# A change to a kernel

A Trainium2 kernel in Tile. Each change is traced through the code before it is run; then its result is given, and at the end why.

## The inputs

From the reference program:

~~~python
D_MODEL = 2048
BATCH = 1
SEQ = 256
DEPTH = 1
DEC_BATCH = 1
DEC_SEQ = 64
PAST_LEN = 128
CHUNK = 64
Q_BLOCK = 128
EPS = 1e-6
NEG = -1e30
N_BRANCH = 4
BRANCH_W = D_MODEL // 4
HEAD_D = 64
H_A = BRANCH_W // HEAD_D
H_B = BRANCH_W // HEAD_D
N_PREV_CHUNKS = 8
B_REACH = N_PREV_CHUNKS * CHUNK
REL_CLIP = 256
H_C = BRANCH_W // (2 * HEAD_D)
T5_BUCKETS = 32
T5_MAX_DIST = 512
H_D = BRANCH_W // HEAD_D
MLA_NOPE = 64
MLA_ROPE = 32
MLA_V = 64
Q_LORA = 3 * D_MODEL // 16
KV_LORA = D_MODEL // 16
ROPE_THETA = 10000.0
MLA_SCALE = (MLA_NOPE + MLA_ROPE) ** -0.5
IN_WIDTHS = (3 * BRANCH_W, 3 * BRANCH_W, 3 * BRANCH_W, Q_LORA + KV_LORA + MLA_ROPE,
             N_BRANCH * BRANCH_W, N_BRANCH * D_MODEL)
D_IN = sum(IN_WIDTHS)
SPLIT_POINTS = tuple(int(c) for c in np.cumsum(IN_WIDTHS)[:-1])
kernel_name = 'hybrid_streaming_encoder_step'
_first_inputs = setup_inputs
_narrow_inputs = setup_inputs
~~~

The reference program's inputs, by name, type and shape:

~~~text
x_prompt: float32 [1, 256, 2048]
x_sample: float32 [1, 64, 2048]
cache_sb_k: float32 [1, 1, 128, 8, 64]
cache_sb_v: float32 [1, 1, 128, 8, 64]
cache_band_k: float32 [1, 1, 128, 8, 64]
cache_band_v: float32 [1, 1, 128, 8, 64]
cache_diff_k: float32 [1, 1, 128, 4, 2, 64]
cache_diff_v: float32 [1, 1, 128, 4, 128]
cache_mla_ckv: float32 [1, 1, 128, 128]
cache_mla_krope: float32 [1, 1, 128, 32]
norm_pre: float32 [1, 2048]
norm_post: float32 [1, 2048]
w_in: float32 [1, 2048, 15392]
band_bias: float32 [1, 513, 8]
t5_table: float32 [32, 4]
diff_lambda: float32 [1, 4, 64]
diff_subln: float32 [1, 128]
mla_q_norm: float32 [1, 384]
mla_w_q_up: float32 [1, 384, 768]
mla_kv_norm: float32 [1, 128]
mla_w_kv_up: float32 [1, 128, 1024]
w_branch: float32 [1, 4, 512, 2048]
w_out: float32 [1, 2048, 2048]
~~~

## The kernel

This version passes the check below. Parts that the changes do not touch are left out, as marked.

~~~python
import math
from contextlib import ExitStack
import numpy as np
import concourse.bass as bass
import concourse.tile as tile
from concourse import mybir
from concourse._compat import with_exitstack
F32 = mybir.dt.float32
F32R = mybir.dt.float32r
AF = mybir.ActivationFunctionType
OP = mybir.AluOpType
AX = mybir.AxisListType
D = 2048
KC = D // 128
SP = 256
SS = 64
T = SP + SS
PAST = 128
EPS = 1e-6
NEG = -1e30
DIN = 15392
COL_A, COL_B, COL_C, COL_D, COL_G, COL_M = 0, 1536, 3072, 4608, 5152, 7200
MLA_SCALE = 96.0 ** -0.5
LAM_INIT = 0.8 - 0.6 * math.exp(-0.0)
NCP = 128
C_TRI, C_MD, C_MS, C_CS, C_OH = 0, 128, 256, 384, 704
NCE = 1088
def make_consts():
# ... lines 29 to 48 left out
    ce[bucket, C_OH + np.arange(384)] = 1.0
    return cp, ce
@with_exitstack
def hybrid_streaming_kernel(ctx, tc, ins, outs):
    nc = tc.nc
    ctx.enter_context(tc.manual_schedule())
    PSUM = bass.MemoryType.PSUM
    def flat(ap, spec):
        return ap.rearrange(spec)
    x_p = flat(ins["x_prompt"], "b s d -> (b s) d")
    x_s = flat(ins["x_sample"], "b s d -> (b s) d")
    w_in = flat(ins["w_in"], "l d e -> (l d) e")
    w_out = flat(ins["w_out"], "l d e -> (l d) e")
# ... lines 62 to 67 left out
    def rows(ap):
        names = "l b s" + "".join(" d%d" % i for i in range(len(ap.shape) - 3))
        tail = " ".join("d%d" % i for i in range(len(ap.shape) - 3))
        return ap.rearrange(f"{names} -> (l b s) ({tail})")
    O = {k: v if len(v.shape) == 2 else rows(v) for k, v in outs.items() if k not in ("xp", "xs")}
    CKT = {"A": ins["sb_k_t"], "B": ins["band_k_t"], "C": ins["diff_k_t"]}
    CV = {"A": rows(ins["cache_sb_v"]), "B": rows(ins["cache_band_v"]), "C": rows(ins["cache_diff_v"])}
    OUTK = {"A": "o_sb_k_t", "B": "o_band_k_t", "C": "o_diff_k_t"}
    OUTV = {"A": ("sb_v_p", "sb_v_s"), "B": ("band_v_p", "band_v_s"), "C": ("diff_v_p", "diff_v_s")}
    cpool = ctx.enter_context(tc.tile_pool(name="cpool", bufs=1))
    wpool = ctx.enter_context(tc.tile_pool(name="wpool", bufs=1))
    xpool = ctx.enter_context(tc.tile_pool(name="xpool", bufs=1))
    sgpool = ctx.enter_context(tc.tile_pool(name="sgpool", bufs=1))
    dpool = ctx.enter_context(tc.tile_pool(name="dpool", bufs=1, space=bass.MemoryType.DRAM))
    psm = ctx.enter_context(tc.tile_pool(name="psm", bufs=2, space=PSUM))
    psa = ctx.enter_context(tc.tile_pool(name="psa", bufs=4, space=PSUM))
    def att():
        return psa.tile([128, 512], F32, name="att", tag="att", bufs=4)
    ppool_ctx = ExitStack()
    ppool = ppool_ctx.enter_context(tc.tile_pool(name="ppool", bufs=1))
    xt = ppool.tile([128, 3, D], F32, name="xt")
    xf = ppool.tile([128, KC, T], F32, name="xf")
    ident = cpool.tile([128, NCP], F32, name="ident")
    npre = cpool.tile([128, KC], F32, name="npre")
    nc.scalar.dma_start(npre, ins["norm_pre"].rearrange("l (k p) -> p (l k)", p=128))
    nc.scalar.dma_start(ident, ins["cp"])
    def load_x(a, b):
        nc.sync.dma_start(xf[:, a:b, :], ins["x_t"][a * 128:b * 128, :].rearrange("(k p) t -> p k t", p=128))
    npost = cpool.tile([128, KC], F32, name="npost")
    nc.scalar.dma_start(npost, ins["norm_post"].rearrange("l (k p) -> p (l k)", p=128))
    eps = cpool.tile([128, 1], F32, name="eps")
    nc.gpsimd.memset(eps, EPS)
    ones = cpool.tile([128, 128], F32, name="ones")
    nc.gpsimd.memset(ones, 1.0)
    xhi = xpool.tile([128, KC, T], F32R, name="xhi", tag="xhi")
    xlo = xpool.tile([128, KC, T], F32R, name="xlo", tag="xlo")
    gate = xpool.tile([128, 4, 4, T], F32, name="gate", tag="gate")
    rstat = cpool.tile([128, 8], F32, name="rstat")
    rbc = cpool.tile([128, 2, T], F32, name="rbc")
    def rb(n, i=0, rows=slice(0, 128), cols=slice(0, T)):
        w = cols.stop - cols.start
        r = rbc[rows, i:i + 1, cols]
        return r if n == 1 else r.to_broadcast([rows.stop - rows.start, n, w])
    def scaled(out, ps, n, i=0, rows=slice(0, 128), cols=slice(0, T)):
        nc.vector.tensor_tensor(out, ps, rb(n, i, rows, cols), op=OP.mult)
    NRAW, NHL = 4, 3
    units = []
    def std_unit(src, kn, cols, mm, post=None):
        units.append(dict(src=src, kn=kn, cols=cols, mm=mm, post=post))
    def emit_load(u, parts=((0, 1),)):
        kn, c = u["kn"], u["cols"]
        if "raw" not in u:
            u["raw"] = wpool.tile([128, 1024], F32, name="raw", tag="raw", bufs=NRAW)
        raw = u["raw"][:, :kn * c].rearrange("p (k c) -> p k c", k=kn)
        src = u["src"].rearrange("(k p) c -> p k c", p=128)
        for a, b in parts:
            k0, k1 = (0, kn) if (a, b) == (0, 1) else (a, b)
            nc.sync.dma_start(raw[:, k0:k1, :], src[:, k0:k1, :])
    def split_part(u, k0, k1):
        a, b = k0 * u["cols"], k1 * u["cols"]
        if "hi" not in u:
            u["hi"] = wpool.tile([128, 1024], F32R, name="whi", tag="whi", bufs=NHL)
            u["lo"] = wpool.tile([128, 1024], F32R, name="wlo", tag="wlo", bufs=NHL)
        h, l, raw = u["hi"][:, a:b], u["lo"][:, a:b], u["raw"][:, a:b]
        nc.scalar.activation(h, raw, AF.Copy)
        nc.vector.tensor_tensor(l, raw, h.bitcast(F32), op=OP.subtract)
    def emit_split(u):
        n = u["kn"] * u["cols"]
        hi = wpool.tile([128, 1024], F32R, name="whi", tag="whi", bufs=NHL)
        raw = u["raw"][:, :n]
        if u.get("pack"):
            hl = hi.rearrange("p (k o c) -> p k o c", o=2, c=u["cols"])
            raw = raw.rearrange("p (k c) -> p k c", c=u["cols"])
            nc.scalar.activation(hl[:, :, 0, :], raw, AF.Copy)
            nc.vector.tensor_tensor(hl[:, :, 1, :], raw, hl[:, :, 0, :].bitcast(F32), op=OP.subtract)
            u["hi"] = hi
            return
        lo = wpool.tile([128, 1024], F32R, name="wlo", tag="wlo", bufs=NHL)
        h, l = hi[:, :n], lo[:, :n]
        if u.get("perm"):
            raw = raw.rearrange("p (h t c) -> p t h c", t=2, c=64)
            h = h.rearrange("p (t h c) -> p t h c", t=2, c=64)
            l = l.rearrange("p (t h c) -> p t h c", t=2, c=64)
        nc.scalar.activation(h, raw, AF.Copy)
        nc.vector.tensor_tensor(l, raw, h.bitcast(F32), op=OP.subtract)
        u["hi"], u["lo"] = hi, lo
    def mm3(out, wh, wl, xh, xl, first, last):
        nc.tensor.matmul(out, wh, xh, start=first, stop=False)
        nc.tensor.matmul(out, wh, xl, start=False, stop=False)
        nc.tensor.matmul(out, wl, xh, start=False, stop=last)
    def group(wsrc, r0, c0, KN, xh, xl, post, x0=0, pers=4):
        box = {}
        def mk(j):
            def mm(u):
                if j == 0:
                    box["ps"] = psm.tile([128, 2, 512], F32, name="pm", tag="pm", bufs=2)
                ps = box["ps"]
                h = u["hi"][:, :pers * 256].rearrange("p (k c) -> p k c", c=256)
                l = u["lo"][:, :pers * 256].rearrange("p (k c) -> p k c", c=256)
                for kk in range(pers):
                    k = j * pers + kk
                    for m in range(2):
                        mm3(ps[:, m, :T], h[:, kk, m * 128:(m + 1) * 128], l[:, kk, m * 128:(m + 1) * 128],
                            xh()[:, x0 + k, :], xl()[:, x0 + k, :], k == 0, k == KN - 1)
            return mm
        for j in range(KN // pers):
            last = j == KN // pers - 1
            std_unit(wsrc[r0 + j * pers * 128:r0 + (j + 1) * pers * 128, c0:c0 + 256], pers, 256, mk(j),
                     (lambda: post(box["ps"])) if last else None)
    XH, XL = (lambda: xhi), (lambda: xlo)
    def win(c0, post):
        group(w_in, 0, c0, KC, XH, XL, post)
    later = []
    MAXH, STEPS = 2, 1
    slot = [0]
    def step(gens, active=None, steps=None):
        n = 0
        for g in list(gens if active is None else gens[:active]):
            if g[1] > slot[0] or (steps and n == steps):
                continue
            n += 1
            try:
                w = next(g[0])
                g[1] = slot[0] + (w or 1)
            except StopIteration:
                gens.remove(g)
    class Queue(list):
        def append(self, g):
            super().append([g, 0])
    light, heavy = Queue(), Queue()
    def defer(fn, n=2):
        later.append([slot[0] + n, fn])
    def run_background():
        for e in list(later):
            if e[0] <= slot[0]:
                later.remove(e)
                e[1]()
        step(light)
        step(heavy, 1 if slot[0] <= M["last_q"] else MAXH, STEPS)
    R = {}
    p1_ctx = ExitStack()
    def open_phase1():
        p1 = p1_ctx.enter_context(tc.tile_pool(name="p1", bufs=1))
        R["p1"] = p1
        ce = p1.tile([128, C_OH], F32, name="ce")
        nc.scalar.dma_start(ce, ins["ce"][:, 0:C_OH])
        oh = p1.tile([128, 384], F32, name="oh", tag="sg1", bufs=1)
        nc.scalar.dma_start(oh, ins["ce"][:, C_OH:NCE])
        R["oh"] = oh
        R["ce"] = ce
        R["tri"] = ce[:, C_TRI:C_TRI + 128]
        mdz = p1.tile([128, 256], F32, name="mdz")
        nc.gpsimd.memset(mdz, 0.0)
        nc.gpsimd.memset(mdz[0:64, 192:256], NEG)
        R["mdz"] = mdz
        sm = p1.tile([128, 64], F32, name="smallp")
        R["sm"] = sm
        nc.scalar.dma_start(sm[:, 0:3], ins["mla_q_norm"].rearrange("l (k p) -> p (l k)", p=128))
        nc.scalar.dma_start(sm[:, 3:4], ins["mla_kv_norm"].rearrange("l (k p) -> p (l k)", p=128))
        nc.scalar.dma_start(sm[:, 4:5], ins["diff_subln"].rearrange("l (k p) -> p (l k)", p=128))
        dl = ins["diff_lambda"].rearrange("l i d -> (l i d)")
        lv = p1.tile([128, 256], F32, name="lv", tag="lv")
        nc.scalar.dma_start(lv, bass.AP(tensor=dl.tensor, offset=dl.offset, ap=[[0, 128], [1, 256]]))
        R["lv"] = lv
        tab = p1.tile([128, 4], F32, name="tab")
# ... lines 233 to 235 left out
        scr = dpool.tile([128, 12, 384], F32, name="scr")
        R["scr"] = scr
        bb = ins["bb"]
        nc.scalar.dma_start(scr[:, 0:8, :], bass.AP(tensor=bb.tensor, offset=bb.offset,
                                                    ap=[[0, 128], [384, 8], [1, 384]]))
    def setup_small():
        yield 6
        sm, p1 = R["sm"], R["p1"]
        lv = R["lv"].rearrange("p (a b d) -> p a b d", a=2, b=2)
        pr = p1.tile([128, 2, 64], F32, name="lvp", tag="lvp")
        nc.vector.tensor_tensor(pr, lv[:, :, 0, :], lv[:, :, 1, :], op=OP.mult)
        nc.vector.tensor_reduce(sm[:, 8:10], pr, axis=AX.X, op=OP.add)
        nc.scalar.activation(sm[:, 10:12], sm[:, 8:10], AF.Exp)
        nc.vector.tensor_tensor(sm[:, 12:13], sm[:, 11:12], sm[:, 10:11], op=OP.subtract)
        nc.vector.tensor_scalar(sm[:, 13:14], sm[:, 12:13], -LAM_INIT, None, op0=OP.add)
        nc.vector.memset(sm[:, 14:15], 1.0)
        nc.vector.tensor_copy(sm[64:128, 14:15], sm[64:128, 13:14])
        nc.vector.tensor_scalar(sm[:, 15:16], sm[:, 4:5], 1.0 - LAM_INIT, None, op0=OP.mult)
        yield
        ps = att()
        nc.tensor.matmul(ps[0:4, :384], R["tab"], R["oh"], start=True, stop=True)
        t5 = p1.tile([4, 384], F32, name="t5", tag="t0", bufs=2)
        nc.vector.tensor_copy(t5, ps[0:4, :384])
        t5d = dpool.tile([4, 384], F32, name="t5d")
        nc.gpsimd.dma_start(t5d, t5)
        t = t5d[0]
        nc.gpsimd.dma_start(R["scr"][:, 8:12, :], bass.AP(tensor=t.tensor, offset=t.offset,
                                                          ap=[[0, 128], [384, 4], [1, 384]]))
    def toeplitz(dst, h, c0, n, r=128):
        s = R["scr"][0, h]
        nc.gpsimd.dma_start(dst, bass.AP(tensor=s.tensor, offset=s.offset + 127 + c0,
                                         ap=[[12 * 384 - 1, r], [1, n]]))
    def load_bias(heads):
        p1 = R["p1"]
        bp = p1.tile([128, 2, 256], F32, name="bp", tag="bp", bufs=2)
        bs = p1.tile([128, 192], F32, name="bs", tag="bs", bufs=2)
        for j, h in enumerate(heads):
            toeplitz(bp[:, j, :], h, 0, 256)
        for j in range(2):
            h = heads[j % len(heads)]
            toeplitz(bs[64 * j:64 * j + 64, 0:64], h, 128, 64, 64)
            toeplitz(bs[64 * j:64 * j + 64, 64:192], h, 0, 128, 64)
        for j in range(len(heads)):
            nc.gpsimd.memset(bp[0:64, j, 192:256], NEG)
        return bp, bs
    def copy_on(i, out, in_):
        if i % 2 == 0:
            nc.vector.tensor_copy(out, in_)
        else:
            nc.scalar.activation(out, in_, AF.Copy)
    def qblk(q, p):
        return q[:, p, 256:384]
    def softmax_front(S, SSp, bias, bsamp, scale, z, mx, st):
        for j in range(2):
            b = bias[j]
            nc.vector.tensor_tensor_reduce(z[:, j * 384:j * 384 + 128], S[j][:, 0:128], b[:, 128:256], scale, -3e38,
                                           OP.add, OP.max, mx[:, 2 * j:2 * j + 1])
            nc.vector.tensor_tensor_reduce(z[:, j * 384 + 128:j * 384 + 384], S[j][:, 128:384], b, scale, -3e38,
                                           OP.add, OP.max, mx[:, 2 * j + 1:2 * j + 2])
        nc.vector.tensor_tensor_reduce(z[:, 768:960], SSp[:, 0:192], bsamp, scale, -3e38,
                                       OP.add, OP.max, mx[:, 4:5])
        nc.vector.tensor_scalar(mx[:, 5:10], mx[:, 0:5], -1.0, None, op0=OP.mult)
        for c, (a, b) in enumerate(BLK):
            nc.scalar.activation(z[:, a:b], z[:, a:b], AF.Exp, bias=mx[:, 5 + c:6 + c], accum_out=st[:, c:c + 1])
    BLK = ((0, 128), (128, 384), (384, 512), (512, 768), (768, 960))
    def pv64(z1, v, vc, n, p, first_use):
# ... lines 302 to 307 left out
                                 z1[:, j * 384 + src:j * 384 + src + w], start=blk == 0, stop=blk == 1)
        for j in range(2):
            nc.tensor.matmul(o[64 * j:64 * j + 64, 256:320], v[:, 2, vc + 64 * j:vc + 64 * j + 64],
                             z1[:, 768 + 64 * j:832 + 64 * j], start=True, stop=False)
        for j in range(2):
            nc.tensor.matmul(o[64 * j:64 * j + 64, 256:320], v[:, 3, vc + 64 * j:vc + 64 * j + 64],
                             z1[:, 896 + 64 * j:960 + 64 * j], start=False, stop=True)
        put(n, p, o[:, :T])
    done = {}
    def put(n, m, o):
        if done.get(("g", n, m)):
            nc.vector.tensor_tensor(gate[:, n, m, :], o, gate[:, n, m, :], op=OP.mult)
        else:
            nc.scalar.activation(gate[:, n, m, :], o, AF.Copy)
        done[("o", n, m)] = True
    def gate_post(n, m0):
        def post(ps):
            s = R["p1"].tile([128, 2, T], F32, name="sg1", tag="sg1", bufs=1)
            scaled(s, ps[:, :, :T], 2)
            fresh = not done.get(("o", n, m0)) and not done.get(("o", n, m0 + 1))
            if fresh:
                nc.scalar.activation(gate[:, n, m0:m0 + 2, :], s, AF.Silu)
            else:
                nc.scalar.activation(s, s, AF.Silu)
            for i in range(2):
                m = m0 + i
                if done.get(("o", n, m)):
                    nc.vector.tensor_tensor(gate[:, n, m, :], gate[:, n, m, :], s[:, i, :], op=OP.mult)
                elif not fresh:
                    nc.vector.tensor_copy(gate[:, n, m, :], s[:, i, :])
                done[("g", n, m)] = True
        return post
    def transposes_pt(z):
        p1 = R["p1"]
        zt = p1.tile([128, 1024], F32, name="zt", tag="t1", bufs=2)
# ... lines 343 to 350 left out
        copy_on(1, zt[:, 768:1024], tp[:, 0:256])
        return zt
    def attn_softmax(kind, n, hf, p, q, k, v, bias_heads=None):
        p1 = R["p1"]
        if kind == "D":
            yield 2
        if bias_heads is not None:
            bp, bsamp = load_bias(bias_heads)
            bias = [bp[:, 0], bp[:, 1 if len(bias_heads) > 1 else 0]]
        else:
            bias = [R["mdz"]] * 2
            bsamp = R["mdz"][:, 0:192]
        z = p1.tile([128, 1024], F32, name="z", tag="t0", bufs=2)
        mx = p1.tile([128, 16], F32, name="mx", tag="mx", bufs=4)
        st = p1.tile([128, 16], F32, name="st", tag="st", bufs=4)
        S = [att(), att()]
        SSp = att()
        if kind == "D":
# ... lines 369 to 375 left out
            scale = MLA_SCALE
        else:
            for j in range(2):
                nc.tensor.matmul(S[j][:, 0:128], q[:, p, j * 384:j * 384 + 128], k[:, p, 0:128], start=True, stop=True)
# ... lines 380 to 387 left out
        if kind != "C":
            for c, (a, b) in enumerate(BLK):
                nc.vector.tensor_scalar(z[:, a:b], z[:, a:b], rs[:, c:c + 1], None, op0=OP.mult)
            yield 2
            zt = transposes_pt(z)
            yield 2
            pv64(zt, v, p * 128, n, 2 * hf + p, False)
            return
        sm = R["sm"]
        nc.vector.tensor_scalar(st[:, 13:15], rs[:, 2:4], sm[:, 13:14], None, op0=OP.mult)
        nc.vector.tensor_tensor(st[:, 15:16], rs[:, 4:5], sm[:, 14:15], op=OP.mult)
        for c in range(2):
            a, b = BLK[c]
            nc.vector.tensor_scalar(z[:, a:b], z[:, a:b], rs[:, c:c + 1], None, op0=OP.mult)
            nc.vector.scalar_tensor_tensor(z[:, a:b], z[:, 384 + a:384 + b], st[:, 13 + c:14 + c], z[:, a:b],
                                           op0=OP.mult, op1=OP.add)
        nc.vector.tensor_scalar(z[:, 768:960], z[:, 768:960], st[:, 15:16], None, op0=OP.mult)
        yield 2
        zt = p1.tile([128, 1024], F32, name="zt", tag="t1", bufs=2)
# ... lines 407 to 421 left out
        oc = p1.tile([128, 3, T], F32, name="oc", tag="t2", bufs=2)
        nc.scalar.activation(oc[:, 0, :], o[:, :T], AF.Copy)
        nc.vector.tensor_tensor(oc[:, 0, 256:320], oc[:, 0, 256:320], o[:, 320:384], op=OP.add)
        nc.scalar.activation(oc[:, 1, :], oc[:, 0, :], AF.Square)
        yield 2
        ps = att()
        nc.tensor.matmul(ps[:, :T], ones, oc[:, 1, :], start=True, stop=True)
        rnorm(oc[:, 2, :], ps[:, :T], 128)
        yield
        nc.vector.scalar_tensor_tensor(oc[:, 0, :], oc[:, 0, :], sm[:, 15:16], oc[:, 2, :], op0=OP.mult, op1=OP.mult)
        put(n, 2 * hf + p, oc[:, 0, :])
    def rnorm(dst, ss, n):
        nc.scalar.activation(dst, ss, AF.Sqrt, bias=eps, scale=1.0 / n)
        nc.vector.reciprocal(dst, dst)
    def attn_stick(n, hf, p, q, k, v):
        p1 = R["p1"]
        t0 = p1.tile([128, 1024], F32, name="a0", tag="t0", bufs=2)
        t1 = p1.tile([128, 1024], F32, name="a1", tag="t1", bufs=2)
        t2 = p1.tile([128, 1024], F32, name="a2", tag="t2", bufs=2)
        S = [att(), att(), att()]
# ... lines 442 to 457 left out
        def mask(t):
            d = t[:, 0:768].rearrange("p (j b c) -> p j b c", j=2, b=3)[:, :, 0:3:2, :]
            md = R["ce"][:, C_MD:C_MD + 128].rearrange("p (j b c) -> p j b c", j=1, b=1).to_broadcast([128, 2, 2, 128])
            nc.vector.tensor_tensor(d, d, md, op=OP.mult)
            nc.vector.tensor_tensor(t[:, 896:1024], t[:, 896:1024], R["ce"][:, C_MS:C_MS + 128], op=OP.mult)
        mask(t2)
        yield 2
        L = [att(), att(), att()]
# ... lines 466 to 481 left out
    def half_branch(kind, n, hf, col):
        H = {}
        def post_q(ps):
            p1 = R["p1"]
            q = p1.tile([128, 2, 640], F32, name="q", tag="q", bufs=3)
            nc.gpsimd.memset(q[64:128, :, 0:320], 0.0)
            nc.gpsimd.memset(q[0:64, :, 320:640], 0.0)
            h0, h1 = slice(0, 64), slice(64, 128)
            scaled(q[0:64, :, 0:320], ps[0:64, :, :T], 2, 1, h0)
            scaled(q[64:128, :, 384:640], ps[64:128, :, 0:256], 2, 1, h1, slice(0, 256))
            scaled(q[64:128, :, 320:384], ps[64:128, :, 256:320], 2, 1, h1, slice(256, 320))
            H["q"] = q
        def post_k(ps):
            p1 = R["p1"]
            k = p1.tile([128, 2, 448], F32, name="k", tag="k", bufs=5)
            H["k"] = k
            scaled(k[:, :, 0:320], ps[:, :, :T], 2)
            f = slice(hf * 256, hf * 256 + 256)
            nc.gpsimd.dma_start(k[:, :, 320:448], CKT[kind][f, :].rearrange("(a p) t -> p a t", p=128))
            defer(lambda: nc.sync.dma_start(O[OUTK[kind]][f, :].rearrange("(a p) t -> p a t", p=128), k[:, :, 0:320]))
        def post_v(ps):
            p1 = R["p1"]
            vt = p1.tile([128, 2, T], F32, name="vt", tag="vt", bufs=1)
            nc.scalar.activation(vt, ps[:, :, :T], AF.Copy)
            v = p1.tile([128, 4, 256], F32, name="v", tag="v", bufs=3)
            H["v"] = v
            nc.gpsimd.memset(v[64:128, 3, :], 0.0)
            nc.gpsimd.dma_start(v[:, 2, :], CV[kind][:, hf * 256:hf * 256 + 256])
            light.append(v_prep(vt))
        def v_prep(vt):
# ... lines 512 to 521 left out
            for b in range(2):
                nc.scalar.activation(v[:, b, :], tp[:, b * 256:(b + 1) * 256], AF.Copy, scale=rstat[:, 3 + b:4 + b])
            nc.scalar.activation(v[0:64, 3, :], ts[0:64, 0:256], AF.Copy, scale=rstat[0:64, 5:6])
            c0 = hf * 256
            def store():
                nc.sync.dma_start(O[OUTV[kind][0]][:, c0:c0 + 256].rearrange("(t p) c -> p t c", p=128), v[:, 0:2, :])
                r0 = 64 if kind == "B" else 0
                nc.sync.dma_start(O[OUTV[kind][1]][r0:r0 + 64, c0:c0 + 256], v[0:64, 3, :])
            defer(store)
            for p in range(2):
                if kind == "A":
                    heavy.append(attn_stick(n, hf, p, H["q"], H["k"], v))
                elif kind == "B":
                    heavy.append(attn_softmax("B", n, hf, p, H["q"], H["k"], v, [4 * hf + 2 * p, 4 * hf + 2 * p + 1]))
                else:
                    heavy.append(attn_softmax("C", n, hf, p, H["q"], H["k"], v, [8 + 2 * hf + p]))
        return [lambda: win(col + hf * 256, post_q), lambda: win(col + 512 + hf * 256, post_k),
                lambda: win(col + 1024 + hf * 256, post_v)]
    M = {}
    def post_d1(ps):
        p1 = R["p1"]
        M["qd"] = p1.tile([128, 3, T], F32, name="qd", tag="t0", bufs=2)
        M["kvd"] = p1.tile([128, 3, T], F32, name="kvd", tag="t1", bufs=2)
        scaled(M["kvd"][:, 0:1, :], ps[:, 1:2, :T], 1)
        scaled(M["qd"][:, 2:3, :], ps[:, 0:1, :T], 1)
        nc.scalar.activation(M["kvd"][:, 1, :], M["kvd"][:, 0, :], AF.Square)
        M["pc"] = p1.tile([128, 128], F32, name="pc", tag="pc")
        nc.gpsimd.dma_start(M["pc"], ins["ckv_t"])
        M["kr"] = sgpool.tile([96, 448], F32, name="kr", tag="sg", bufs=4)
        nc.gpsimd.dma_start(M["kr"][64:96, T:448], ins["krope_t"])
        light.append(kv_norm())
    def kv_norm():
        p1 = R["p1"]
# ... lines 555 to 558 left out
        rnorm(kvd[:, 2, :], ps[:, :T], 128)
        nc.vector.scalar_tensor_tensor(kvd[:, 0, :], kvd[:, 0, :], R["sm"][:, 3:4], kvd[:, 2, :], op0=OP.mult, op1=OP.mult)
        M["ch"] = sgpool.tile([128, 448], F32R, name="ch", tag="sg", bufs=4)
        M["cl"] = sgpool.tile([128, 448], F32R, name="cl", tag="sg", bufs=4)
# ... lines 563 to 565 left out
        nc.vector.tensor_tensor(M["cl"][:, T:448], M["pc"], M["ch"][:, T:448].bitcast(F32), op=OP.subtract)
        defer(lambda: nc.sync.dma_start(O["o_ckv_t"], kvd[:, 0, :]))
    def post_d0(ps):
        p1 = R["p1"]
        qd = M["qd"]
        scaled(qd[:, 0:2, :], ps[:, :, :T], 2)
        sq = p1.tile([128, 3, T], F32, name="sq", tag="t2", bufs=2)
        nc.scalar.activation(sq, qd, AF.Square)
        M["sq"] = sq
        light.append(q_norm())
    def q_norm():
        p1 = R["p1"]
        yield 2
        qd, sq = M["qd"], M["sq"]
        ps = att()
        for k in range(3):
            nc.tensor.matmul(ps[:, :T], ones, sq[:, k, :], start=k == 0, stop=k == 2)
        rnorm(sq[:, 0, :], ps[:, :T], 384)
        yield
        M["qh"] = p1.tile([128, 3, T], F32R, name="qh", tag="t1", bufs=2)
        M["ql"] = p1.tile([128, 3, T], F32R, name="ql", tag="t2", bufs=2)
        for k in range(3):
            nc.vector.scalar_tensor_tensor(qd[:, k, :], qd[:, k, :], R["sm"][:, k:k + 1], sq[:, 0, :],
                                           op0=OP.mult, op1=OP.mult)
        nc.scalar.activation(M["qh"], qd, AF.Copy)
        nc.vector.tensor_tensor(M["ql"], qd, M["qh"].bitcast(F32), op=OP.subtract)
    def krope_units():
        box = {}
        def mk(j):
            def mm(u):
                if j == 0:
                    box["ps"] = psm.tile([128, 2, 512], F32, name="pm", tag="pm", bufs=2)
                h = u["hi"].rearrange("p (k c) -> p k c", c=128)
                ps = box["ps"][:, 0, :T]
                for kk in range(8):
                    k = 8 * j + kk
                    nc.tensor.matmul(ps, h[:, kk, :], xhi[:, k, :], start=k == 0, stop=False)
                    nc.tensor.matmul(ps, h[:, kk, :], xlo[:, k, :], start=False, stop=k == 15)
            return mm
        def post():
            p1, ps, ce, kr = R["p1"], box["ps"], R["ce"], M["kr"]
            ka = p1.tile([96, 2, T], F32, name="ka", tag="rt", bufs=1)
            nc.scalar.activation(ka[0:64, 0, :], ps[64:128, 0, :T], AF.Copy)
            nc.vector.tensor_tensor(ka[0:64, 0, :], ka[0:64, 0, :], ps[0:64, 0, :T], op=OP.add)
            nc.vector.tensor_tensor(ka[0:64, 0, :], ka[0:64, 0, :], rbc[0:64, 0, :], op=OP.mult)
            nc.vector.tensor_tensor(kr[64:96, 0:T], ka[0:32, 0, :], ce[0:32, C_CS:C_CS + T], op=OP.mult)
            nc.vector.tensor_tensor(ka[64:96, 1, :], ka[32:64, 0, :], ce[32:64, C_CS:C_CS + T], op=OP.mult)
            nc.vector.tensor_tensor(kr[64:96, 0:T], kr[64:96, 0:T], ka[64:96, 1, :], op=OP.add)
            defer(lambda: nc.sync.dma_start(O["o_krope_t"], kr[64:96, 0:T]))
        for j in range(2):
            units.append(dict(src=w_kr[j * 1024:(j + 1) * 1024, :], kn=8, cols=64, mm=mk(j),
                              post=post if j == 1 else None, pack=True))
    def kv_unit(hf):
        def mm(u):
# ... lines 620 to 622 left out
            ps = psm.tile([128, 2, 512], F32, name="pm", tag="pm", bufs=2)
# ... lines 624 to 626 left out
            v = p1.tile([128, 4, 256], F32, name="v", tag="v", bufs=3)
# ... lines 628 to 630 left out
            TT = ((0, 128, 0), (128, 128, 1), (320, 128, 2), (256, 64, 3))
# ... lines 632 to 635 left out
            for i in range(2):
                k = p1.tile([96, 2, 448], F32, name="kd", tag="k", bufs=5)
# ... lines 638 to 642 left out
            for i in range(2):
                nc.vector.tensor_copy(M["k", 2 * hf + i][64:96],
                                      M["kr"][64:96].rearrange("p (o c) -> p o c", o=1).to_broadcast([32, 2, 448]))
        units.append(dict(src=w_kvup[:, hf * 512:(hf + 1) * 512], kn=1, cols=512, mm=mm, post=None, perm=True))
    def q_unit(p):
        box = {}
        def mm(u):
            h = u["hi"][:, :768].rearrange("p (k c) -> p k c", c=256)
            l = u["lo"][:, :768].rearrange("p (k c) -> p k c", c=256)
            ps = psm.tile([128, 2, 512], F32, name="pm", tag="pm", bufs=2)
            box["ps"] = ps
            for j in range(2):
                for k in range(3):
                    mm3(ps[:, j, :T], h[:, k, j * 128:(j + 1) * 128], l[:, k, j * 128:(j + 1) * 128],
                        M["qh"][:, k, :], M["ql"][:, k, :], k == 0, k == 2)
        def post():
            p1, ps, ce = R["p1"], box["ps"], R["ce"]
            if p % 2 == 0:
                M["q"] = p1.tile([96, 4, T], F32, name="qm", tag="q", bufs=3)
            q = M["q"]
            i = 2 * (p % 2)
            c = ce[64:96, C_CS:C_CS + T].rearrange("p (o c) -> p o c", o=1).to_broadcast([32, 2, T])
            s = ce[96:128, C_CS:C_CS + T].rearrange("p (o c) -> p o c", o=1).to_broadcast([32, 2, T])
            t = p1.tile([96, 2, T], F32, name="rt", tag="rt", bufs=1)
            nc.scalar.activation(q[0:64, i:i + 2, :], ps[0:64, :, :T], AF.Copy)
            nc.vector.tensor_tensor(q[64:96, i:i + 2, :], ps[64:96, :, :T], c, op=OP.mult)
            nc.vector.tensor_tensor(t[64:96], ps[96:128, :, :T], s, op=OP.mult)
            nc.vector.tensor_tensor(q[64:96, i:i + 2, :], q[64:96, i:i + 2, :], t[64:96], op=OP.add)
            heavy.append(attn_softmax("D", 3, p // 2, p % 2, q, M["k", p], M["v", p // 2]))
        units.append(dict(src=w_qup[:, p * 256:(p + 1) * 256], kn=3, cols=256, mm=mm, post=post))
    win(COL_D + 256, post_d1)
    win(COL_D, post_d0)
    krope_units()
    def gates(n, m):
        win(COL_G + n * 512 + m * 256, gate_post(n, 2 * m))
# ... lines 678 to 688 left out
    q_unit(3)
    M["last_q"] = len(units)
    for f in half_branch("A", 0, 1, COL_A) + half_branch("B", 1, 0, COL_B):
        f()
# ... lines 693 to 702 left out
    for m in range(2):
        gates(2, m)
    n_phase1 = len(units)
    P2 = {}
    p2_ctx = ExitStack()
    SG = {}
    def merge_post(n):
        def post(ps):
            s = sgpool.tile([128, 2, T], F32, name="sg", tag="sg", bufs=4)
            scaled(s, ps[:, :, :T], 2)
            nc.scalar.activation(s, s, AF.Sigmoid)
            SG[n] = s
        return post
    def open_phase2():
        while light or heavy or later:
            slot[0] += 1
            run_background()
        p1_ctx.close()
        pool = p2_ctx.enter_context(tc.tile_pool(name="p2", bufs=1))
        P2["ghi"] = pool.tile([128, 16, T], F32R, name="ghi")
        P2["glo"] = pool.tile([128, 16, T], F32R, name="glo")
        P2["yhi"] = pool.tile([128, 16, T], F32R, name="yhi")
        P2["ylo"] = pool.tile([128, 16, T], F32R, name="ylo")
        P2["pool"] = pool
    def split_gated(n):
        def fn():
            g = gate[:, n]
            h, l = P2["ghi"][:, 4 * n:4 * n + 4, :], P2["glo"][:, 4 * n:4 * n + 4, :]
            for m in range(4):
                nc.scalar.activation(h[:, m], g[:, m], AF.Copy)
                nc.vector.tensor_tensor(l[:, m], g[:, m], h[:, m].bitcast(F32), op=OP.subtract)
        return fn
    def branch_post(i, n, dp):
        def post(ps):
            pool = P2["pool"]
            if i == 0:
                P2["acc"] = pool.tile([128, 2, T], F32, name="acc", tag="acc", bufs=2)
                nc.vector.tensor_tensor(P2["acc"], ps[:, :, :T], SG[n], op=OP.mult)
                return
            acc = P2["acc"]
            t = pool.tile([128, 2, T], F32, name="yt", tag="yt", bufs=2)
            nc.vector.tensor_tensor(t, ps[:, :, :T], SG[n], op=OP.mult)
            nc.vector.tensor_tensor(acc, acc, t, op=OP.add)
            if i == 3:
                yh, yl = P2["yhi"][:, 2 * dp:2 * dp + 2, :], P2["ylo"][:, 2 * dp:2 * dp + 2, :]
                nc.scalar.activation(yh, acc, AF.Copy)
                nc.vector.tensor_tensor(yl, acc, yh.bitcast(F32), op=OP.subtract)
        return post
    GH, GL = (lambda: P2["ghi"]), (lambda: P2["glo"])
    order = (3, 0, 1, 2)
    pre = {}
    for dp in range(8):
        def branch(i, n):
            group(w_br, n * 512, dp * 256, 4, GH, GL, branch_post(i, n, dp), x0=4 * n)
        if dp == 0:
            for n in order:
                win(COL_M + n * D, merge_post(n))
            base = len(units) - 4
            for i in range(4):
                pre[base + i] = ([open_phase2] if i == 0 else []) + [split_gated(order[i])]
            for i, n in enumerate(order):
                branch(i, n)
        else:
            for i, n in enumerate(order):
                win(COL_M + n * D + dp * 256, merge_post(n))
                branch(i, n)
    E = {}
    def open_phase3():
        ytp = xpool.tile([128, 2, D], F32, name="ytp", tag="xhi")
        xrp = xpool.tile([128, 2, D], F32, name="xrp", tag="xlo")
        gs = xpool.tile([128, 2, 1024], F32, name="gs", tag="gate")
        E["y"], E["ys"] = ytp, gs[:, 0]
        E["x"], E["xs"] = xrp, gs[:, 1]
        nc.sync.dma_start(xrp, x_p.rearrange("(t p) d -> p t d", p=128))
        for h in range(2):
            nc.sync.dma_start(gs[64 * h:64 * h + 64, 1], x_s[:, h * 1024:(h + 1) * 1024])
        E["acc"] = P2["pool"].tile([128, T], F32, name="sacc", tag="sacc")
        E["fin"] = P2["pool"].tile([128, 8], F32, name="fin", tag="fin")
    def out_post(g):
        def post(ps):
            pool = P2["pool"]
            yg = sgpool.tile([128, 2, T], F32, name="yg", tag="sg", bufs=4)
            sq = pool.tile([128, 2, T], F32, name="ysq", tag="yt", bufs=2)
            for i in range(2):
                nc.scalar.activation(sq[:, 1 - i, :], ps[:, 1 - i, :T], AF.Square)
                nc.vector.tensor_scalar(yg[:, i, :], ps[:, i, :T], npost[:, 2 * g + i:2 * g + i + 1], None, op0=OP.mult)
            if g == 0:
                nc.vector.tensor_tensor(E["acc"], sq[:, 0, :], sq[:, 1, :], op=OP.add)
            else:
                for i in range(2):
                    nc.vector.tensor_tensor(E["acc"], E["acc"], sq[:, i, :], op=OP.add)
            if g == 6:
                nc.scalar.activation(E["fin"][:, 6:7], eps, AF.Sqrt)
            def tr():
                e = 2 * g
                for t in range(2):
                    tp = att()
                    for i in range(2):
                        nc.tensor.transpose(tp[:, i * 128:(i + 1) * 128], yg[:, i, t * 128:(t + 1) * 128], ident)
                    nc.scalar.activation(E["y"][:, t, e * 128:(e + 2) * 128], tp[:, 0:256], AF.Copy)
                tp = att()
                for i in range(2):
                    nc.tensor.transpose(tp[0:64, i * 128:(i + 1) * 128], yg[:, i, 256:320], ident)
                r, c = (0, e) if e < 8 else (64, e - 8)
                nc.scalar.activation(E["ys"][r:r + 64, c * 128:(c + 2) * 128], tp[0:64, 0:256], AF.Copy)
            E["tr"] = tr
            if g < 7:
                def gen():
                    yield
                    tr()
                light.append(gen())
        return post
    YH, YL = (lambda: P2["yhi"]), (lambda: P2["ylo"])
    pre[len(units)] = [open_phase3]
    for g in range(8):
        group(w_out, 0, g * 256, KC, YH, YL, out_post(g))
    load_x(0, 2)
    emit_load(units[0], ((0, 2),))
    load_x(2, 4)
    emit_load(units[0], ((2, 4),))
    load_x(4, 8)
    emit_load(units[1])
    load_x(8, 12)
    emit_load(units[2])
    load_x(12, 16)
    nc.sync.dma_start(xt[:, 0:2, :], x_p.rearrange("(t p) d -> p t d", p=128))
    nc.sync.dma_start(xt[0:64, 2, :], x_s)
    junk = ppool.tile([128, D], F32, name="junk")
    TN = ((0, 128), (1, 128), (2, 64))
    def x_chunk(a, b):
        for k in range(a, b):
            nc.scalar.activation(xhi[:, k, :], xf[:, k, :], AF.Copy, scale=npre[:, k:k + 1])
            nc.vector.scalar_tensor_tensor(xlo[:, k, :], xf[:, k, :], npre[:, k:k + 1], xhi[:, k, :].bitcast(F32),
                                           op0=OP.mult, op1=OP.subtract)
    def x_stats():
        nc.scalar.activation(junk, xt[:, 0, :], AF.Square, accum_out=rstat[:, 0:1])
        nc.vector.scalar_tensor_tensor(junk[0:64], xt[0:64, 2, :], 1.0, xt[0:64, 2, :], op0=OP.mult, op1=OP.mult,
                                       accum_out=rstat[0:64, 2:3])
        nc.scalar.activation(junk, xt[:, 1, :], AF.Square, accum_out=rstat[:, 1:2])
        nc.scalar.activation(rstat[:, 3:5], rstat[:, 0:2], AF.Sqrt, bias=eps, scale=1.0 / D)
        nc.scalar.activation(rstat[0:64, 5:6], rstat[0:64, 2:3], AF.Sqrt, bias=eps[0:64], scale=1.0 / D)
        nc.vector.reciprocal(rstat[:, 3:5], rstat[:, 3:5])
        nc.vector.reciprocal(rstat[0:64, 5:6], rstat[0:64, 5:6])
    def x_rbc():
        tp = att()
        for t, n in TN:
            nc.tensor.transpose(tp[:, t * 128:t * 128 + n], rstat[:n, 3 + t:4 + t].to_broadcast([n, 128]), ident[:n, :n])
        nc.scalar.activation(rbc[:, 0, :], tp[:, :T], AF.Copy)
        nc.vector.tensor_scalar(rbc[:, 1, :], tp[:, :T], 0.125, None, op0=OP.mult)
        ppool_ctx.close()
        open_phase1()
        light.append(setup_small())
        nc.gpsimd.dma_start(O["o_band_k_past"], rows(ins["cache_band_k"])[64:128, :])
        nc.gpsimd.dma_start(O["band_v_s"][0:64, :], CV["B"][64:128, :])
    early = {0: lambda: x_chunk(8, 12), 1: lambda: x_chunk(12, 16), 3: x_stats}
    late = {6: x_rbc}
    late_post = {3: 6}
    AHEAD = 2
    x_chunk(0, 2)
    split_part(units[0], 0, 2)
    x_chunk(2, 4)
    split_part(units[0], 2, 4)
    x_chunk(4, 8)
    emit_split(units[1])
    for i, u in enumerate(units):
        slot[0] = i
        if i + NRAW - 1 < len(units):
            emit_load(units[i + NRAW - 1])
        for fn in pre.get(i, ()):
            fn()
        if i in early:
            early[i]()
        if i + AHEAD < len(units):
            emit_split(units[i + AHEAD])
        if i in late:
            late[i]()
        run_background()
        u["mm"](u)
        if u["post"] and i not in late_post:
            u["post"]()
        for j, at in late_post.items():
            if at == i:
                units[j]["post"]()
    E["tr"]()
    fin, acc = E["fin"], E["acc"]
    ps = att()
    for t in range(2):
        nc.tensor.matmul(ps[:, 2 * t:2 * t + 2], acc[:, t * 128:(t + 1) * 128], ones[:, 0:2], start=True, stop=True)
    for h in range(2):
        nc.tensor.matmul(ps[64 * h:64 * h + 64, 4:6], acc[:, 256:320], ones[:, 0:2], start=True, stop=True)
    nc.scalar.activation(fin[:, 0:6], ps[:, 0:6], AF.Sqrt, bias=eps, scale=1.0 / D)
    nc.vector.reciprocal(fin[:, 0:6], fin[:, 0:6])
    for t in range(2):
        for a, b in (((0, 512), (512, 1024), (1024, 2048)) if t == 0 else ((0, 1024), (1024, 2048))):
            y = E["y"][:, t, a:b]
            nc.vector.scalar_tensor_tensor(y, y, fin[:, 2 * t:2 * t + 1], E["x"][:, t, a:b], op0=OP.mult, op1=OP.add)
            nc.sync.dma_start(o_xp[t * 128:(t + 1) * 128, a:b], y)
    for c in range(2):
        a, b = c * 512, (c + 1) * 512
        y = E["ys"][:, a:b]
        nc.vector.scalar_tensor_tensor(y, y, fin[:, 4:5], E["xs"][:, a:b], op0=OP.mult, op1=OP.add)
        for h in range(2):
            nc.sync.dma_start(o_xs[:, h * 1024 + a:h * 1024 + b], y[64 * h:64 * h + 64])
    p2_ctx.close()
_INS = ["x_prompt", "x_sample", "cache_sb_v", "cache_band_k", "cache_band_v", "cache_diff_v",
        "norm_pre", "norm_post", "w_in", "t5_table",
        "diff_lambda", "diff_subln", "mla_q_norm", "mla_kv_norm", "mla_w_kv_up", "w_branch", "w_out"]
_OUTS = [("xp", (1, SP, D)), ("xs", (1, SS, D)),
# ... lines 911 to 914 left out
def kernel(**inputs):
# ... lines 916 to 919 left out
    arrays["bb"] = np.ascontiguousarray(np.asarray(inputs["band_bias"])[0, 511:127:-1, :].T)
    x_p, x_s = np.asarray(inputs["x_prompt"])[0], np.asarray(inputs["x_sample"])[0]
    arrays["x_t"] = np.ascontiguousarray(np.concatenate([x_p, x_s]).T)
    for n in ("sb_k", "band_k", "diff_k", "mla_ckv", "mla_krope"):
        arrays[n.replace("mla_", "") + "_t"] = np.ascontiguousarray(np.asarray(inputs["cache_" + n])[0, 0].reshape(PAST, -1).T)
# ... lines 925 to 930 left out
    for n, a in arrays.items():
        feed[f"in_{n}"] = a
        ins[n] = nc.dram_tensor(f"in_{n}", a.shape, mybir.dt.from_np(a.dtype), kind="ExternalInput").ap()
    for n, s in _OUTS:
        outs[n] = nc.dram_tensor(f"out_{n}", s, F32, kind="ExternalOutput").ap()
# ... lines 936 to 939 left out
    def token_major(a, shape):
        a = np.ascontiguousarray(a.T)
        return a[:SP].reshape(1, 1, SP, *shape), a[SP:].reshape(1, 1, SS, *shape)
    sb_k_p, sb_k_s = token_major(o["o_sb_k_t"], (8, 64))
    band_k_p, band_k_new = token_major(o["o_band_k_t"], (8, 64))
# ... lines 945 to 947 left out
    krope_p, krope_s = token_major(o["o_krope_t"], (32,))
    return (o["xp"], o["xs"], sb_k_p, o["sb_v_p"], band_k_p, o["band_v_p"], diff_k_p, o["diff_v_p"], ckv_p, krope_p,
            sb_k_s, o["sb_v_s"], band_k_s, o["band_v_s"], diff_k_s, o["diff_v_s"], ckv_s, krope_s)
~~~

## The check

Each version is built for the chip and then run in the instruction-level simulator with its race detector on. The run must end, and the outputs must be finite and agree with the reference within bounds. A version can fail by a data race, a semaphore race, a deadlock, NaN or inf, wrong values, a read of memory that it has not written, or a refusal by the build. The simulator fills memory that was never written with NaN and refuses most reads of bytes that still belong to an earlier tile. Tile gives a tile its slot at its first write; tiles of one tag take their slots in the order in which the code first writes them, while other ready work may be reordered; a deadlock over slots is found when the kernel is built.

## Change 1, to the kernel above

~~~diff
--- before.py
+++ after.py
@@ -110,7 +110,7 @@
         return r if n == 1 else r.to_broadcast([rows.stop - rows.start, n, w])
     def scaled(out, ps, n, i=0, rows=slice(0, 128), cols=slice(0, T)):
         nc.vector.tensor_tensor(out, ps, rb(n, i, rows, cols), op=OP.mult)
-    NRAW, NHL = 4, 3
+    NRAW, NHL = 4, 4
     units = []
     def std_unit(src, kn, cols, mm, post=None):
         units.append(dict(src=src, kn=kn, cols=cols, mm=mm, post=post))
@@ -211,7 +211,7 @@
         R["p1"] = p1
         ce = p1.tile([128, C_OH], F32, name="ce")
         nc.scalar.dma_start(ce, ins["ce"][:, 0:C_OH])
-        oh = p1.tile([128, 384], F32, name="oh", tag="sg1", bufs=1)
+        oh = p1.tile([128, 384], F32, name="oh", tag="rt", bufs=1)
         nc.scalar.dma_start(oh, ins["ce"][:, C_OH:NCE])
         R["oh"] = oh
         R["ce"] = ce
@@ -322,7 +322,7 @@
         done[("o", n, m)] = True
     def gate_post(n, m0):
         def post(ps):
-            s = R["p1"].tile([128, 2, T], F32, name="sg1", tag="sg1", bufs=1)
+            s = R["p1"].tile([128, 2, T], F32, name="sg1", tag="rt", bufs=1)
             scaled(s, ps[:, :, :T], 2)
             fresh = not done.get(("o", n, m0)) and not done.get(("o", n, m0 + 1))
             if fresh:
@@ -734,13 +734,19 @@
         return fn
     def branch_post(i, n, dp):
         def post(ps):
-            pool = P2["pool"]
+            if "scr" not in P2:
+                P2["scr"] = xpool.tile([128, 4936], F32, name="scr2", tag="gate")
+                P2["n"] = 0
+            scr = P2["scr"]
+            def part(c):
+                return scr[:, 2048 + c * 640:2688 + c * 640].rearrange("p (a t) -> p a t", a=2)
             if i == 0:
-                P2["acc"] = pool.tile([128, 2, T], F32, name="acc", tag="acc", bufs=2)
+                P2["acc"] = part(dp % 2)
                 nc.vector.tensor_tensor(P2["acc"], ps[:, :, :T], SG[n], op=OP.mult)
                 return
             acc = P2["acc"]
-            t = pool.tile([128, 2, T], F32, name="yt", tag="yt", bufs=2)
+            P2["n"] += 1
+            t = part(2 + P2["n"] % 2)
             nc.vector.tensor_tensor(t, ps[:, :, :T], SG[n], op=OP.mult)
             nc.vector.tensor_tensor(acc, acc, t, op=OP.add)
             if i == 3:
@@ -770,19 +776,18 @@
     def open_phase3():
         ytp = xpool.tile([128, 2, D], F32, name="ytp", tag="xhi")
         xrp = xpool.tile([128, 2, D], F32, name="xrp", tag="xlo")
-        gs = xpool.tile([128, 2, 1024], F32, name="gs", tag="gate")
+        gs = P2["scr"][:, 0:2048].rearrange("p (a c) -> p a c", a=2)
         E["y"], E["ys"] = ytp, gs[:, 0]
         E["x"], E["xs"] = xrp, gs[:, 1]
         nc.sync.dma_start(xrp, x_p.rearrange("(t p) d -> p t d", p=128))
         for h in range(2):
             nc.sync.dma_start(gs[64 * h:64 * h + 64, 1], x_s[:, h * 1024:(h + 1) * 1024])
-        E["acc"] = P2["pool"].tile([128, T], F32, name="sacc", tag="sacc")
-        E["fin"] = P2["pool"].tile([128, 8], F32, name="fin", tag="fin")
+        E["acc"] = P2["scr"][:, 4608:4928]
+        E["fin"] = P2["scr"][:, 4928:4936]
     def out_post(g):
         def post(ps):
-            pool = P2["pool"]
             yg = sgpool.tile([128, 2, T], F32, name="yg", tag="sg", bufs=4)
-            sq = pool.tile([128, 2, T], F32, name="ysq", tag="yt", bufs=2)
+            sq = P2["scr"][:, 2048 + (g % 4) * 640:2688 + (g % 4) * 640].rearrange("p (a t) -> p a t", a=2)
             for i in range(2):
                 nc.scalar.activation(sq[:, 1 - i, :], ps[:, 1 - i, :T], AF.Square)
                 nc.vector.tensor_scalar(yg[:, i, :], ps[:, i, :T], npost[:, 2 * g + i:2 * g + i + 1], None, op0=OP.mult)
@@ -825,8 +830,6 @@
     load_x(8, 12)
     emit_load(units[2])
     load_x(12, 16)
-    nc.sync.dma_start(xt[:, 0:2, :], x_p.rearrange("(t p) d -> p t d", p=128))
-    nc.sync.dma_start(xt[0:64, 2, :], x_s)
     junk = ppool.tile([128, D], F32, name="junk")
     TN = ((0, 128), (1, 128), (2, 64))
     def x_chunk(a, b):
@@ -834,11 +837,16 @@
             nc.scalar.activation(xhi[:, k, :], xf[:, k, :], AF.Copy, scale=npre[:, k:k + 1])
             nc.vector.scalar_tensor_tensor(xlo[:, k, :], xf[:, k, :], npre[:, k:k + 1], xhi[:, k, :].bitcast(F32),
                                            op0=OP.mult, op1=OP.subtract)
-    def x_stats():
-        nc.scalar.activation(junk, xt[:, 0, :], AF.Square, accum_out=rstat[:, 0:1])
-        nc.vector.scalar_tensor_tensor(junk[0:64], xt[0:64, 2, :], 1.0, xt[0:64, 2, :], op0=OP.mult, op1=OP.mult,
-                                       accum_out=rstat[0:64, 2:3])
-        nc.scalar.activation(junk, xt[:, 1, :], AF.Square, accum_out=rstat[:, 1:2])
+    def load_xt(t):
+        n = TN[t][1]
+        nc.sync.dma_start(xt[:n, t, :], x_p[t * 128:(t + 1) * 128, :] if t < 2 else x_s)
+    def x_stat(t):
+        if t < 2:
+            nc.scalar.activation(junk, xt[:, t, :], AF.Square, accum_out=rstat[:, t:t + 1])
+        else:
+            nc.vector.scalar_tensor_tensor(junk[0:64], xt[0:64, 2, :], 1.0, xt[0:64, 2, :], op0=OP.mult, op1=OP.mult,
+                                           accum_out=rstat[0:64, 2:3])
+    def x_rms():
         nc.scalar.activation(rstat[:, 3:5], rstat[:, 0:2], AF.Sqrt, bias=eps, scale=1.0 / D)
         nc.scalar.activation(rstat[0:64, 5:6], rstat[0:64, 2:3], AF.Sqrt, bias=eps[0:64], scale=1.0 / D)
         nc.vector.reciprocal(rstat[:, 3:5], rstat[:, 3:5])
@@ -854,35 +862,37 @@
         light.append(setup_small())
         nc.gpsimd.dma_start(O["o_band_k_past"], rows(ins["cache_band_k"])[64:128, :])
         nc.gpsimd.dma_start(O["band_v_s"][0:64, :], CV["B"][64:128, :])
-    early = {0: lambda: x_chunk(8, 12), 1: lambda: x_chunk(12, 16), 3: x_stats}
-    late = {6: x_rbc}
-    late_post = {3: 6}
-    AHEAD = 2
+    early = {0: [lambda: load_xt(0), lambda: x_chunk(8, 12)], 1: [lambda: load_xt(1), lambda: x_chunk(12, 16)],
+             2: [lambda: load_xt(2)], 4: [lambda: x_stat(2), lambda: x_stat(0)], 5: [lambda: x_stat(1)], 6: [x_rms]}
+    late = {7: x_rbc}
+    late_post = {3: 7}
+    AHEAD = NHL - 1
     x_chunk(0, 2)
     split_part(units[0], 0, 2)
     x_chunk(2, 4)
     split_part(units[0], 2, 4)
     x_chunk(4, 8)
-    emit_split(units[1])
+    for i in range(1, AHEAD):
+        emit_split(units[i])
     for i, u in enumerate(units):
         slot[0] = i
         if i + NRAW - 1 < len(units):
             emit_load(units[i + NRAW - 1])
         for fn in pre.get(i, ()):
             fn()
-        if i in early:
-            early[i]()
+        for fn in early.get(i, ()):
+            fn()
         if i + AHEAD < len(units):
             emit_split(units[i + AHEAD])
         if i in late:
             late[i]()
         run_background()
         u["mm"](u)
-        if u["post"] and i not in late_post:
-            u["post"]()
         for j, at in late_post.items():
             if at == i:
                 units[j]["post"]()
+        if u["post"] and i not in late_post:
+            u["post"]()
     E["tr"]()
     fin, acc = E["fin"], E["acc"]
     ps = att()
~~~

### Trace

1. Hunks in order.
- `NHL` 3→4: tags `whi`, `wlo` get 4 slots each, +8 KiB per partition.
- `oh` moves from tag `sg1` to tag `rt` (bufs=1).
- `gate_post`'s `s` moves to tag `rt` as well.
- `branch_post`: `acc` and `t` become column ranges of a new tile `scr2` [128,4936], xpool tag `gate`.
- `open_phase3`: `gs`, `E["acc"]`, `E["fin"]` become ranges of `scr2`.
- `out_post`: `sq` becomes a range of `scr2` chosen by `g % 4`.
- The `xt` loads leave the prologue.
- `x_stats` splits into `x_stat` and `x_rms`; the `xt` loads go into `load_xt`.
- Schedule: `x_rbc` at trip 7, unit 3's post at trip 7, `AHEAD = 3`, prologue splits units 1 and 2, late posts run before the unit's own post.

2. Weight pipeline. The prologue loads raw for units 0, 1, 2 and splits 0, 1, 2. Trip 0: `emit_load(units[3])`, then `emit_split(units[3])`, then `mm` of unit 0. Both indices are now `i+3`, and the load is written before the split, so `u["raw"]` exists. Raw for unit i+3 takes the slot of raw i−1, read by a split three trips back. `whi` for unit i+3 takes the slot of unit i−1, whose `mm` was issued in trip i−1. Live hi tiles are i..i+3, four of four. Trip 50: load 53, split 53, mm 50. The last three trips skip both under the same bound. Pack units take no `wlo`, which only lowers that count. This ring turns without a cycle.

3. Trips 0 to 7 and `psm` (2 slots). Units 0–3 are `win(COL_D + 256, post_d1)`, 4–7 are `win(COL_D, post_d0)`, 8–9 are krope. Group one takes `pm` slot 0 at trip 0, group two slot 1 at trip 4. Trip 7 runs `x_rbc`, `run_background`, mm 7, then `units[3]["post"]()` (`post_d1`), then `post_d0`. Question: does `post_d0` find `M["qd"]`? The late-post loop now precedes the unit's own post, so `post_d1` creates `qd` first. Krope's `pm` at trip 8 needs slot 0, freed by `post_d1`'s reads at trip 7. Both posts need `rbc` and `R["p1"]`, made earlier in trip 7.

4. Statistics. `load_xt(0)`, `(1)`, `(2)` at trips 0, 1, 2 write `xt[:128,0]`, `xt[:128,1]`, `xt[:64,2]`. `TN` is defined before use. Readers are `x_stat(2)`, `x_stat(0)` at trip 4 and `x_stat(1)` at trip 5. `x_rms` at trip 6 reads `rstat[:, 0:2]` and `rstat[0:64, 2:3]`, exactly the written cells. The `junk` writes from DVE and ScalarE are write-after-write on one tile, which Tile orders. `ppool_ctx.close()` comes at trip 7, after every `xf`, `xt`, `junk` access. `xlo`/`xhi` chunks 8–12 are written in trip 0 and 12–16 in trip 1, ahead of units 2 and 3.

5. Tag `rt`, one slot: `oh` then `ka`. `oh` is written at trip 7, and its only printed reader is the matmul in `setup_small`. That generator first steps in trip 7: `yield 6` sets the wake time to 13. Trip 13 runs the `sm` arithmetic, and trip 14 issues the matmul on `R["oh"]`. `krope_units` post runs at trip 9 and writes `ka` (tag `rt`, bufs=1) by `nc.scalar.activation(ka[0:64, 0, :], ps[64:128, 0, :T], AF.Copy)`. So `ka` is written five trips before `oh`'s reader in program order. In the passing code the reader came at trip 13, and `oh` shared only with `sg1`, first written in a gate post.

6. Does that wait close a cycle? `ka`'s first write needs `oh` released, which needs the trip-14 matmul. That matmul needs `R["tab"]`, `oh` and an `att` slot. Under `tc.manual_schedule()` with engine queues in written order:
- ScalarE blocks at trip 9 on the `ka` copy.
- Trip 10's `emit_split(units[13])` has its `nc.scalar.activation(h, raw, AF.Copy)` behind that block.
- Unit 13's matmuls need it, and they precede the trip-14 `oh` matmul on TensorE. The Trainium skill's page on TensorE states that matmuls stay in program order.
That is a cycle: ScalarE waits for TensorE, and TensorE waits for ScalarE.

7. The same question if ready work may be reordered. The `oh` matmul's `att()` tile must be first written after earlier `att` tiles. Those are `x_rbc`'s `tp` (trip 7), `kv_norm`'s `ps` (from trip 8, lines left out) and `q_norm`'s `ps` (trip 10, after `yield 2` at trip 8). `q_norm` needs `sq` from `post_d0`, independent of `ka`. The units after 9 (lines 678–688) are left out. If a `kv_unit` or attention step between trips 10 and 14 takes `att` tiles that hang on `kr`, the tag order still closes the cycle. Otherwise a scheduler could hoist the `oh` matmul. The printed lines do not settle this. The `t5` copy uses tag `t0` but does not hold `oh`. With a fixed order the cycle of step 6 is certain.

8. Later `rt` users. `q_unit`'s `t` and `gate_post`'s `s` are each written and fully read inside one post, [96,2,320] and [128,2,320], 2560 bytes. They follow each other without overlap.

9. `scr2` on tag `gate`. It has 4936×4 = 19744 bytes against `gate`'s 4·4·320·4 = 20480, so the slot does not grow. The last `gate` readers are `split_gated` at trips base..base+3, with `base = len(units) - 4`, the last four merge units. The first `branch_post` belongs to the unit at base+4 (KN 4, pers 4, one unit), after all four splits. The slot is free by then.

10. Ranges of `scr2`. `part(0..3)` are 2048–2688, 2688–3328, 3328–3968, 3968–4608. `acc` alternates 0/1 by `dp`, and `t` alternates 3, 2, 3. `gs` is 0–2048, `E["acc"]` 4608–4928 (320 wide), `fin` 4928–4936: disjoint, and ending at the tile's size. `sq` for g=0 overwrites part 0 after dp=6's `acc` was split. Each part is written whole before it is read. `ys` is written by `tr` for g=0..7 over both partition halves. `fin[:, 0:6]` is written by the Sqrt before use. All are accesses of one tile with tracked dependencies.

11. Space. `wpool` grows from 40 to 48 KiB. Phase 1 gives back 2560 bytes by dropping `sg1`, a net +5.5 KiB. Phase 2 drops `acc` 5120, `yt` 5120, `sacc` 1280 and `fin`, more than the growth. The phase-1 total cannot be formed, since tiles in the omitted lines are unseen; a refusal for space stays possible.

12. Weighing. The first fault met is the `rt` slot: `ka` at trip 9 needs the slot that `oh` holds until trip 14. With the manual schedule's order this gives the ScalarE/TensorE cycle, found at build time. A phase-1 space refusal ranks second, as only possible. The phase-2 and phase-3 changes close. The forecast is a deadlock over the `rt` slot.

Verdict before the run: it deadlocks (chance of passing: 17 in 100).

### Result

The version deadlocked.

~~~text
DeadlockException: Deadlock detected!
Tile ka_493 (needed by I-494, InstActivation from kernel.py::608) is waiting for a slot of tag 'rt' of pool 'p1' (bufs=1); all of that tag's slots are held by oh_394.
If the tiles on a line above must be live at the same time, raise bufs= for their tag or give some of them another tag.
  line 946, in kernel: with tile.TileContext(nc) as tc:
~~~

## Trying a fix

Steps 5 and 6 found this: `oh_394` holds the one `rt` slot that `ka_493` waits for, because of the change's new tag for `oh`. A repair must free that slot without regrowing `sg1`; the 2048-byte `bp` slots suit, being unused until B attention.

~~~diff
--- before.py
+++ after.py
@@ -212,5 +212,5 @@
         ce = p1.tile([128, C_OH], F32, name="ce")
         nc.scalar.dma_start(ce, ins["ce"][:, 0:C_OH])
-        oh = p1.tile([128, 384], F32, name="oh", tag="rt", bufs=1)
+        oh = p1.tile([128, 384], F32, name="oh", tag="bp", bufs=2)
         nc.scalar.dma_start(oh, ins["ce"][:, C_OH:NCE])
         R["oh"] = oh
~~~

`ka` now opens `rt` alone. `oh` needs 1536 bytes of a 2048-byte `bp` slot, so no pool grows beyond the change. Its matmul at trip 14 precedes the first `load_bias`, which follows a whole B branch of projections. The remaining `rt` tiles are consumed within their posts. Phase-1 space, still partly unseen, and the left-out units that now find `kv_norm` one trip later are the remaining risks, both moderate. Chance of passing: 82 in 100.

The patched version passed the check.

The pass confirms that the `rt` wait is gone and no second deadlock or phase-1 space refusal follows, though the patched version was not run on a chip. The patch cures the fault for the check and keeps every other line of the change. It lends `oh` one `bp` slot until its matmul. The first `load_bias` need not follow a whole branch of projections, as the try says: its printed caller follows the three projections of one `half_branch`, twelve units. Units 0 to 9 come before any of these, so trip 14 precedes it, unless a left-out line calls `load_bias` elsewhere.

## Why change 1 failed

The deciding rule comes from the message and the code: tiles that share a `bufs=1` tag cannot be live together, so the next tile's first write waits for the last use of the one before, here the read of `oh` by its matmul. Before the change, `oh` shared `sg1` with the `s` of `gate_post`, while the krope post had `rt` to itself at that point. The deadlock message prints the slot wait, not the edge that closes the cycle; the one in step 6 remains likely.

On a chip. The build stops while the instructions are being ordered, so no program exists and nothing reaches a chip.

The trace in hindsight. One count in step 2 is false: with `AHEAD = 3` unit i−1 is split at trip i−4, so its raw slot was read four trips back, not three; the step's conclusion stands. Step 5 decided it. Step 6 closed the cycle on the assumption that `tc.manual_schedule()` keeps written order; the deadlock agrees, though the message does not print that edge. Step 7 leaned on left-out lines; the deadlock shows that `oh` was not released ahead of `ka`, but not whether written order or the `att` tag order held the matmul back. The space refusal that step 11 left possible, also on unseen tiles, did not come in the patched version, which drops no slot of the failing one and enlarges none. That pass also agrees with steps 2 to 4 and 8 to 10, in the simulator only.

To carry over. When a tile is moved onto another tag, find the trip of its last use, counting any `yield` delay in a background generator. A later tile of that tag can be first written only when one of the tag's `bufs` slots is free. Where that write must wait for a use that stands later in the code, check that the use does not wait for the write in turn, through data, slots or the order of an engine's queue.
